# A change to a kernel

A Trainium2 kernel in raw Bass. Each change is traced through the code before it is run; then its result is given, and at the end why.

## The inputs

From the reference program:

~~~python
D_MODEL = 1024
BATCH = 1
SEQ = 256
DEPTH = 1
N_MIXERS = 4
HEAD_DIM = 64
N_Q_HEADS = D_MODEL // HEAD_DIM
N_KV_HEADS = 4
GQA_GROUP = N_Q_HEADS // N_KV_HEADS
ATTN_Q_DIM = N_Q_HEADS * HEAD_DIM
ATTN_KV_DIM = N_KV_HEADS * HEAD_DIM
ATTN_IN_DIM = ATTN_Q_DIM + 2 * ATTN_KV_DIM
SWA_WINDOW = 128
SWA_BLOCK = 128
MOBA_BLOCK = 256
MOBA_TOP_K = 3
MOBA_Q_CHUNK = 64
GLA_HEADS = 4
GLA_KEY_DIM = D_MODEL // (2 * GLA_HEADS)
GLA_VAL_DIM = D_MODEL // GLA_HEADS
GLA_GATE_RANK = 16
GLA_GATE_TEMP = 16.0
GLA_IN_DIM = 2 * GLA_HEADS * GLA_KEY_DIM + 2 * GLA_HEADS * GLA_VAL_DIM + GLA_GATE_RANK
HGRN_EXPAND = 128
HGRN_HEADS = D_MODEL // HGRN_EXPAND
HGRN_KEY_DIM = HGRN_EXPAND
HGRN_VAL_DIM = D_MODEL // HGRN_HEADS
HGRN_IN_DIM = 4 * D_MODEL
LIN_CHUNK = 64
D_FF = ((8 * D_MODEL + 3 * 256 - 1) // (3 * 256)) * 256
RMS_EPS = 1e-6
DEPTH_2 = 2
N_EVEN = (DEPTH_2 + 1) // 2
N_ODD = DEPTH_2 // 2
A_WIDTH = D_MODEL // 2
A_HEADS = 4
A_HEAD_DIM = A_WIDTH // A_HEADS
C_NOPE = 64
def setup_inputs(seed=0):
    out = dict(first_inputs(seed))
    for name, value in second_inputs(seed + 1).items():
        if name != "x":
            out[name + "_2"] = value
    return out
def setup_inputs(seed=0):
    import zlib
    import numpy as np
    out = dict(_drawn_inputs(seed))
    spreads = {}
    factors = {'norm_mix': 3.932,
     'norm_ffn': 3.049,
     'ab_norm_2': 3.131,
     'ab_head_g_2': 8.0,
     'ab_v_g_2': 6.694,
     'ab_bs_2': 6.406,
     'c_norm_2': 8.0,
     'c_q_g_2': 8.0,
     'c_kv_g_2': 8.0,
     'ffn_norm_2': 2.67,
     'final_norm_2': 2.84}
    for name, (base, spread) in spreads.items():
        noise = np.random.default_rng([zlib.crc32(name.encode()), seed]).standard_normal(out[name].shape)
        drawn = base * np.exp(spread * noise) if base else spread * noise
        out[name] = __import__('jax').numpy.asarray(drawn.astype(out[name].dtype))
    for name, factor in factors.items():
        out[name] = (out[name] * factor).astype(out[name].dtype)
    return out
~~~

## The kernel

This version passes the check below. Parts that the changes do not touch are left out, as marked.

~~~python
import math
from contextlib import ExitStack
import concourse.bass as bass
from concourse import mybir
F32 = mybir.dt.float32
F32R = mybir.dt.float32r
I32 = mybir.dt.int32
ALU = mybir.AluOpType
ACT = mybir.ActivationFunctionType
AX = mybir.AxisListType.X
P = 128
SEQ = 256
NT = SEQ // P
DM = 1024
KT = DM // P
# ... lines 16 to 21 left out
CW = 256
N1 = FF1 // CW
N2 = FF2 // CW
# ... lines 25 to 37 left out
SLOTS = 4
SLOT = 2048
class Chunk:
    def __init__(self, index, slot, use, prev, shape):
        self.index, self.slot, self.use, self.prev, self.shape = index, slot, use, prev, shape
def weight_schedule():
# ... lines 44 to 48 left out
    def add(phase, shape, slot=None):
# ... lines 50 to 57 left out
    for _ in range(6):
        add("swa_in", (KT, CW))
    for _ in range(4):
        add("swa_out", (2, DM))
    up, spare, gate, down = [cycle[(at[0] + i) % SLOTS] for i in range(SLOTS)]
    add("ffn1", (KT, CW), up)
    add("ffn1", (KT, CW), spare)
    for _ in range(N1 - 2):
        add("ffn1", (KT, CW), gate)
        add("ffn1", (2, DM), down)
        add("ffn1", (KT, CW), up)
    add("ffn1", (KT, CW), gate)
    add("ffn1", (KT, CW), up)
    add("ffn1", (2, DM), down)
    add("ffn1", (2, DM), spare)
    cycle[:] = gate, up, spare, down
    at[0] = 0
    for i in range(13):
        if i == 3:
            at[0] += 1
        add("ab_in", (KT // 2, 2 * CW) if i < 4 else (KT, 16 if i == 4 else CW))
    for _ in range(4):
        add("ab_out", (2, DM))
    def squared_relu(phase):
        add(phase, (KT, CW))
        add(phase, (KT, CW))
        for _ in range(N2 - 2):
            add(phase, (2, DM))
            add(phase, (KT, CW))
# ... lines 87 to 89 left out
    for n in (KVL + CR, KVL + CR, QL, QL):
        add("c_in", (KT // 2, n))
# ... lines 92 to 99 left out
def build(nc, t_in, out):
# ... lines 101 to 103 left out
    with ctx:
        def sb(name, shape, dt=F32):
            return ctx.enter_context(nc.sbuf_tensor(name, shape, dt))
        w_raw = [sb(f"w_raw{s}", [P, SLOT]) for s in range(SLOTS)]
        w_hi = [sb(f"w_hi{s}", [P, SLOT], F32R) for s in range(SLOTS)]
        w_lo = [sb(f"w_lo{s}", [P, SLOT], F32R) for s in range(SLOTS)]
        def view(ring, ch):
            k, n = ch.shape
# ... lines 112 to 119 stand in the diff
        ident = sb("ident", [P, P])
        swap = sb("swap", [P, P])
        sel = sb("sel", [AH, AH, P])
        wsT = sb("wsT", [P, BG, P])
        bs_all = sb("bs_all", [P, BG, P])
        dist = sb("dist", [P, SWA_COLS])
        gain_cols = sb("gain_cols", [P, KT])
        ARENA = 13700
        arena = sb("arena", [P, ARENA])
        ssq = sb("ssq", [P, NT, 2])
        mean_sq = sb("mean_sq", [P, NT])
        rstd = sb("rstd", [P, NT])
        var = sb("var", [P, NT])
        rsq = sb("rsq", [P, NT])
        minus_half = sb("minus_half", [P, 16])
        one = sb("one", [AH, 1])
        sinks = sb("sinks", [P, NQH])
        pcols = sb("pcols", [P, 48])
        gate_b = sb("gate_b", [16, 1])
        pos_i = sb("pos_i", [P, NT], I32)
        pos_f = sb("pos_f", [P, NT])
        freq = sb("freq", [P, HALF])
        ang = sb("ang", [P, NT, HALF])
        turns = sb("turns", [P, NT, HALF])
        cosr = sb("cosr", [P, NT, HALF])
        cos = sb("cos", [P, NT, HALF])
        sin = sb("sin", [P, NT, HALF])
        used = [0]
        def take(parts, *shape):
            n = math.prod(shape)
            a = arena[0:parts, used[0]:used[0] + n]
            used[0] += n
            assert used[0] <= ARENA, used[0]
            if len(shape) == 1:
                return a
            names = "abcd"[:len(shape)]
            return a.rearrange(f"p ({' '.join(names)}) -> p {' '.join(names)}",
                               **{names[i]: shape[i] for i in range(len(shape))})
# ... lines 158 to 163 stand in the diff
        swa_v = take(P, NT, NKV * HD)
        swa_s = take(P, 3, 4, SWA_COLS + 2)
        SWA_PARTS = ((0, 1 + P), (1 + P, 2 + SWA_COLS))
        swa_pT = take(P, 2, 12, P)
        x_cols = swa_pT.rearrange("p a b c -> p (a b c)")[:, 0:KT * SEQ].rearrange("p (k t c) -> p k t c", k=KT, t=NT)
# ... lines 169 to 206 left out
        uT_hi = w_hi[plain_slot][:].rearrange("p (t k c) -> p t k c", t=NT, k=KT)
        uT_lo = w_lo[plain_slot][:].rearrange("p (t k c) -> p t k c", t=NT, k=KT)
# ... lines 209 to 249 left out
        psum = ctx.enter_context(nc.psum_tensor("bank", [P, 8, 512], F32))
        bank = [psum[:, i] for i in range(8)]
        S = {n: ctx.enter_context(nc.semaphore(n)) for n in (
            "hi_done lo_done mm_done acc_done head_loaded head3_loaded head4_loaded xq0_loaded xq1_loaded xq2_loaded xq3_loaded head_hi head_lo x0_loaded x1_loaded sinks_loaded small_loaded ws_loaded pos_loaded "
            "gain_loaded cgain_loaded consts_ready dist_step "
            "resid_ready ssq_ready rstd_ready xn_ready t_psum xTh_ready xTl_ready "
            "rope_angle rope_ready "
# ... lines 257 to 263 stand in the diff
            "qk_padded conv_begun conv_ready qk_ready v1_ready u_ready vb_ready sig_ready "
            "vb_sumsq vb_rstd vn_ready sp_psum sp_read nM_psum e_exp e_ready st_psum w_ready num_psum num_ready "
            "h_sumsq h_rstd hn_ready hT_psum ab_full ab_hi ab_lo pads_ready "
# ... lines 267 to 296 left out
        V_TILE = (5, 3)
        HALF_D = (slice(0, DM // 2), slice(DM // 2, DM))
        def half_turn(n, t, j):
# ... lines 300 to 305 stand in the diff
            return t, k, bank[LAT_BANK[i]][:, 0:(k.stop - k.start) * P].rearrange("p (k c) -> p k c", c=P)
        def mixed(ch, e, cols):
            return view(w_raw, ch).rearrange("p k (h e) -> p k h e", e=e)[:, :, :, cols]
# ... lines 309 to 332 left out
        def _(sp):
# ... lines 334 to 343 left out
            def load(ch, src, it=0, stride=0):
                if ch.prev is not None:
                    sp.wait_ge(S["lo_done"], ch.prev + 1 + it * stride)
                sp.dma_start(view(w_raw, ch), src).then_inc(loaded[ch.slot], 16)
# ... lines 348 to 355 left out
            for q, done in enumerate((S["head_loaded"], S["head1_loaded"], S["head2_loaded"], loaded[head[0].slot])):
                k = slice(2 * q, 2 * q + 2)
                sp.dma_start(x_cols[:, k], t_in["x_quarters"][q]).then_inc(S[f"xq{q}_loaded"], 16)
                if q:
                    sp.dma_start(view(w_raw, head[0])[:, k], w[5][:, k]).then_inc(done, 16)
            for half, done in enumerate((S["head3_loaded"], loaded[head[1].slot])):
                k = slice(4 * half, 4 * half + 4)
                sp.dma_start(view(w_raw, head[1])[:, k], w[4][:, k]).then_inc(done, 16)
            for t, done in enumerate((S["head4_loaded"], loaded[head[2].slot])):
                sp.dma_start(x_res[:, t], t_in["x"][0, t * P:(t + 1) * P]).then_inc(S[("x0_loaded", "x1_loaded")[t]], 16)
                k = slice(4 * t, 4 * t + 4)
                sp.dma_start(view(w_raw, head[2])[:, k], w[0][:, k]).then_inc(done, 16)
# ... lines 368 to 377 left out
            load(c[1], gu[:, :, N1])
# ... lines 379 to 433 left out
        def _(pool):
# ... lines 435 to 499 left out
            pool.wait_ge(S["mm_done"], sched["ab_in"][3].index + 1)
# ... lines 501 to 545 left out
        def _(act):
# ... lines 547 to 552 left out
            act.dma_start(view(w_raw, sched["swa_in"][0])[:, 0:2], t_in["swa_w_in_blocks"][5][:, 0:2]).then_inc(S["head_loaded"], 16)
            split = [0]
            def high(ch, it=0, stride=0):
                act.wait_ge(loaded[ch.slot], 16 * (ch.use + 1) + it * (16 if stride else 0))
                if ch.prev is not None:
                    act.wait_ge(S["mm_done"], ch.prev + 1 + it * stride)
                act.activation(view(w_hi, ch), view(w_raw, ch), ACT.Copy).then_inc(S["hi_done"], 1)
            def high_half(ch, half):
                if half == 0:
                    act.wait_ge(loaded[ch.slot], 16 * (ch.use + 1))
                    act.wait_ge(S["mm_done"], ch.prev + 1)
                ins = act.activation(view(w_hi, ch)[:, half], view(w_raw, ch)[:, half], ACT.Copy)
# ... lines 565 to 570 left out
            def sum_squares(n, t, js=(0, 1)):
                for j in js:
                    if n == 0:
                        act.wait_ge(S[("x0_loaded", "x1_loaded")[t]], 16)
                    elif n == 3:
                        act.wait_ge(S["xn_ready"], xn_turn(2, t, j))
                        act.activation(squares[:, t, HALF_D[j]], x_res[:, t, HALF_D[j]], ACT.Square, scale=DM ** -0.5,
# ... lines 578 to 583 left out
                    aside = (ab_junk if n == 2 else squares if n in UNSCALED else x_norm)[:, t, HALF_D[j]]
                    act.activation(aside, x_res[:, t, HALF_D[j]], ACT.Square, scale=DM ** -0.5,
                                   accum_out=ssq[:, t, j:j + 1]).then_inc(S["ssq_ready"], 1)
# ... lines 587 to 594 stand in the diff
                sum_squares(n, 1)
                transposed_high(use, 1)
                high_upto(then)
# ... lines 598 to 602 left out
            def head_x_high(q):
                act.wait_ge(S[f"xq{q}_loaded"], 16)
                for k in (2 * q, 2 * q + 1):
                    last = act.activation(xT_hi[:, :, k, :], x_cols[:, k], ACT.Copy, scale=gain_cols[:, k:k + 1])
                last.then_inc(S["xTh_ready"], 1)
            def head_high(ch, at, ready, done):
                act.wait_ge(ready, 16)
                act.activation(view(w_hi, ch)[:, at], view(w_raw, ch)[:, at], ACT.Copy).then_inc(done, 1)
            act.wait_ge(S["warm_ready"], 1)
            act.activation(cosr[:, 0, 0:NT], warm[:, 0:NT], ACT.Square)
# ... lines 613 to 624 left out
            act.wait_ge(S["mm_done"], c[0].index + 1)
            act.wait_ge(S["rstd_ready"], NT)
            for t in range(NT):
                last = act.activation(swa_v[:, t], bank[V_TILE[t]][:, 0:CW], ACT.Copy, scale=rstd[:, t:t + 1])
# ... lines 629 to 639 left out
            def swa_transposed(g, u):
# ... lines 641 to 643 left out
                act.activation(swa_pT[:, g % 2, 4 * u:4 * u + 4, :].rearrange("p a b -> p (a b)"),
                               bank[SWA_PT_BANK[g][u]][:], ACT.Copy).then_inc(S["swa_pt_ready"], 1)
            def swa_operand(g):
                act.wait_ge(S["swa_o_psum"], g + 1)
                act.activation(xT_hi[:, :, 2 * g:2 * g + 2, :], bank[3][:].rearrange("p (k t c) -> p t k c", t=NT, k=2),
                               ACT.Copy).then_inc(S["swa_oh_ready"], 1)
# ... lines 650 to 679 left out
            c = sched["ffn1"]
            enter(1, 1, c[3].index + 1)
            def silu_gate(ch, i, it=0):
# ... lines 683 to 688 stand in the diff
            def first_hidden_high(transposed, count, ready):
                act.wait_ge(S[transposed], count)
                act.activation(ff_hi[0][:], bank[2][:].rearrange("p (a b) -> p a b", a=2), ACT.Copy).then_inc(S[ready], 1)
            silu_gate(c[0], 0)
            high_upto(c[3].index + 1)
            first_hidden_high("ff1_t", 1, "ff1_hi")
            high_upto(c[4].index + 1)
            silu_gate(c[2], 1)
            high(c[5])
            high(c[6])
# ... lines 699 to 710 stand in the diff
                high(ch)
            silu_gate(c[-4], N1 - 1)
            split[0] = c[-1].index + 1
            high_upto(c[-1].index + 2)
            hidden_high(N1 - 1, buf=1)
            c = sched["ab_in"]
            def plain_high(t):
                for half in range(2):
                    act.wait_ge(S["t_psum"], 4 * (2 - 1) + 2 * t + half + 1)
                    act.activation(uT_hi[:, t, 4 * half:4 * half + 4, :].rearrange("p k c -> p (k c)"),
# ... lines 721 to 728 stand in the diff
                    act.activation(ab_v1[:, t, :, 0:AD], bank[4 + t][:].rearrange("p (a b) -> p a b", a=AH),
                                   ACT.Copy, scale=ab_rc[:, t:t + 1]).then_inc(S["v1_ready"], 1)
            def spatial_values():
                act.wait_ge(S["mm_done"], c[3].index + 1)
# ... lines 733 to 735 left out
            def token_factors():
                act.wait_ge(S["ab_rc_ready"], NT)
                for t in range(NT):
                    last = act.activation(ab_diag[:, t], ident[:], ACT.Copy, scale=ab_rc[:, t:t + 1])
# ... lines 740 to 759 left out
            act.wait_ge(S["mm_done"], c[4].index + 1)
# ... lines 761 to 765 left out
            for i in range(4):
                ch = c[5 + i]
                act.wait_ge(S["mm_done"], ch.index + 1)
                act.activation(ab_pad[:, 2 * i:2 * i + 2, 2:2 + SEQ], pairs(5 + i), ACT.Copy).then_inc(S["qk_padded"], 1)
                for f in range(2):
                    j = 8 * (CONV // 2) + 2 * i + f
                    last = act.activation(ab_cv[:, 2 * i + f], pairs(5 + i)[:, f], ACT.Copy, scale=pcols[:, j:j + 1])
# ... lines 773 to 778 left out
            def gating_u(i):
                ch = c[9 + i]
                act.wait_ge(S["mm_done"], ch.index + 1)
                act.activation(ab_u[:, 2 * i:2 * i + 2, :], pairs(9 + i), ACT.Gelu_apprx_tanh).then_inc(S["u_ready"], 1)
            def output_gate(i):
                ch = c[11 + i]
                act.wait_ge(S["mm_done"], ch.index + 1)
# ... lines 786 to 793 left out
            def numerators(h):
                for d in range(2):
                    act.wait_ge(S["num_psum"], 2 * h + d + 1)
                    act.activation(ab_num[:, d, h], bank[4 + d][:, 0:2 * (AD + 1)].rearrange("p (t v) -> p t v", t=NT),
                                   ACT.Copy).then_inc(S["num_ready"], 1)
            def full_high(j):
                act.wait_ge(S["ab_full"], j + 1)
                k = ab_slot[j]
                act.activation(xT_hi[:, :, k, :], ab_cv[:, j, :].rearrange("p (t c) -> p t c", t=NT),
                               ACT.Copy).then_inc(S["ab_hi"], 1)
            act.wait_ge(S["conv_ready"], 4)
            act.activation(ab_pad[:, :, 0:SEQ], ab_cv[:], ACT.Silu).then_inc(S["qk_ready"], 1)
# ... lines 806 to 832 left out
            def relu_square(f, ch, i, buf, it=0):
                act.wait_ge(S["mm_done"], ch.index + 1 + 4 * it)
                if not (f == 0 and i == 0):
                    act.wait_ge(S["ff2_lo"], N2 * f + i + 2 * it)
# ... lines 837 to 842 stand in the diff
                act.activation(ff_act[:], bank[0][:].rearrange("p (a b) -> p a b", a=2), ACT.Relu).then_inc(S["ff2_relu"], 1)
                first_hidden_high("ff2_t", f + 1, "ff2_hi")
                for t in range(NT):
                    sum_squares((4, 6)[f], t)
                high_upto(c[4].index + 1)
                relu_square(f, c[1], 1, 1)
                high_upto(c[5].index + 1)
                if f == 0:
                    act.wait_ge(S["rope_angle"], 1)
                    act.activation(sin[:], ang[:], ACT.Sin)
# ... lines 853 to 862 stand in the diff
                relu_square(f, c[-5], N2 - 2, 0)
                high_upto(c[-1].index + 2)
                relu_square(f, c[-3], N2 - 1, 1)
# ... lines 866 to 875 left out
            def latent_squares(i):
# ... lines 877 to 879 left out
                else:
                    act.wait_ge(S["mm_done"], sched["c_in"][(3, 1)[j]].index + 1)
# ... lines 882 to 884 left out
                act.activation(x_norm[:, t, a], bank[4 + 2 * t + 1 - j][:, 0:a.stop - a.start], ACT.Square,
                               scale=(QL, KVL)[j] ** -0.5, accum_out=c_ss[:, t, j:j + 1]).then_inc(S["c_ssq"], 1)
            def latent_high(i):
                act.wait_ge(S["c_t_psum"], i + 1)
                t, k, src = latent_psum(i)
                act.activation(xT_hi[:, t, k, :], src, ACT.Copy).then_inc(S["c_xh"], 1)
            def high_values(ch):
                act.wait_ge(loaded[ch.slot], 16 * (ch.use + 1))
                act.wait_ge(S["mm_done"], ch.prev + 1)
                act.activation(headed(value_part(w_hi, ch), CV), raw_values(ch), ACT.Copy).then_inc(S["c_vh"], 1)
            def high_keys(ch):
                act.activation(headed(nope_part(w_hi, ch), CN), raw_nope(ch), ACT.Copy).then_inc(S["hi_done"], 1)
                split[0] += 1
            def high_queries(ch):
                act.wait_ge(loaded[ch.slot], 16 * (ch.use + 1))
                act.wait_ge(S["mm_done"], ch.prev + 1)
                act.activation(headed(nope_part(w_hi, ch), CN), raw_nope(ch), ACT.Copy)
                act.activation(headed(rope_part(w_hi, ch), CR), raw_rope(ch), ACT.Copy).then_inc(S["hi_done"], 1)
                split[0] += 1
            def values(count, i, t):
                act.wait_ge(S["c_v_psum"], count)
                act.activation(c_v[:, t, i * 512:(i + 1) * 512], bank[V_BANK[i][t]][:], ACT.Copy).then_inc(S["c_v_ready"], 1)
            def query_tiles(n):
                act.wait_ge(S["c_qn_psum"], n + 1)
                act.activation(c_qn[:, 2 * n:2 * n + 2, :].rearrange("p a b -> p (a b)"), bank[QN_BANK[n]][:],
                               ACT.Copy, scale=-SCALE).then_inc(S["c_qn_ready"], 1)
            def rope_raw(j):
                act.wait_ge(S["mm_done"], sched["c_uq"][2 * j + 1].index + 1)
                act.activation(c_raw[:, j], bank[QR_BANK[j]][:], ACT.Copy).then_inc(S["c_raw_ready"], 1)
# ... lines 914 to 926 left out
            act.activation(c_cs.rearrange("p a b -> p (a b)"), bank[1][:], ACT.Copy, scale=-SCALE).then_inc(S["c_cs_ready"], 1)
# ... lines 928 to 940 left out
            act.activation(c_kr, bank[4][:, 0:SEQ], ACT.Copy).then_inc(S["c_krT_ready"], 1)
# ... lines 942 to 955 left out
            def denominators(n):
# ... lines 957 to 959 left out
                act.activation(c_R, bank[1][:], ACT.Copy).then_inc(S["c_R_ready"], 1)
            def output_high(n):
                act.wait_ge(S["c_of_ready"], n + 1)
                act.activation(xT_hi[:, :, 2 * n:2 * n + 2, :], features(c_of), ACT.Copy).then_inc(S["c_oh"], 1)
# ... lines 964 to 984 left out
        def _(dve):
# ... lines 986 to 992 left out
            def low(ch, it=0, stride=0):
                dve.wait_ge(S["hi_done"], ch.index + 1 + it * stride)
                dve.tensor_tensor(view(w_lo, ch), view(w_raw, ch), view(w_hi, ch).bitcast(F32),
                                  ALU.subtract).then_inc(S["lo_done"], 1)
            def low_half(ch, half):
                if half == 0:
                    dve.wait_ge(S["hi_done"], ch.index + 1)
                ins = dve.tensor_tensor(view(w_lo, ch)[:, half], view(w_raw, ch)[:, half],
                                        view(w_hi, ch)[:, half].bitcast(F32), ALU.subtract)
# ... lines 1002 to 1012 left out
                                             in1=gain[:, n % 2, d], op0=ALU.mult, op1=ALU.mult).then_inc(S["xn_ready"], 1)
            def transposed_low(n, t, halves=(0, 1)):
# ... lines 1015 to 1022 stand in the diff
                    d = HALF_D[j]
                    if (t, j) == (1, 1):
                        dve.wait_ge(S["mm_done"], sched[phase_of_norm[n]][-1].index + 1)
# ... lines 1026 to 1036 left out
            def enter(use, n, second, then):
                def part(half):
                    dve.wait_ge(S["hi_done"], second.index + 1)
                    k = slice(4 * half, 4 * half + 4)
                    return dve.tensor_tensor(view(w_lo, second)[:, k], view(w_raw, second)[:, k],
                                             view(w_hi, second)[:, k].bitcast(F32), ALU.subtract)
# ... lines 1043 to 1058 left out
            def enter_deferred(use, n, then, second=None):
                def part(half):
# ... lines 1061 to 1063 left out
                    return dve.tensor_tensor(view(w_lo, second)[:, k], view(w_raw, second)[:, k],
                                             view(w_hi, second)[:, k].bitcast(F32), ALU.subtract)
# ... lines 1066 to 1105 left out
            def head_x_low(q):
                dve.wait_ge(S["xTh_ready"], q + 1)
# ... lines 1108 to 1111 left out
            def head_low(ch, at, ready, count, done):
                dve.wait_ge(ready, count)
                dve.tensor_tensor(view(w_lo, ch)[:, at], view(w_raw, ch)[:, at], view(w_hi, ch)[:, at].bitcast(F32),
                                  ALU.subtract).then_inc(done, 1)
# ... lines 1116 to 1133 left out
            dve.wait_ge(S["mm_done"], c[1].index + 1)
# ... lines 1135 to 1142 left out
            def queries(i):
                dve.wait_ge(S["mm_done"], c[2 + i].index + 1)
# ... lines 1145 to 1161 left out
            def swa_maxima(g):
# ... lines 1163 to 1165 left out
                for t, (a, b) in enumerate(SWA_PARTS):
                    last = dve.tensor_reduce(swa_mx[:, t, hs], swa_s[:, g % 3, :, a:b], axis=AX, op=ALU.max)
# ... lines 1168 to 1177 left out
            def swa_operand(g):
                dve.wait_ge(S["swa_oh_ready"], g + 1)
                k = slice(2 * g, 2 * g + 2)
                dve.tensor_tensor(xT_lo[:, :, k, :], bank[3][:].rearrange("p (k t c) -> p t k c", t=NT, k=2),
                                  xT_hi[:, :, k, :].bitcast(F32), ALU.subtract).then_inc(S["swa_ol_ready"], 1)
# ... lines 1183 to 1214 left out
            swa_operand(3)
            low_upto(o[0].index + 1 + SLOTS)
            c = sched["ffn1"]
# ... lines 1218 to 1227 stand in the diff
                                  ff_hi[0][:].bitcast(F32), ALU.subtract).then_inc(S[ready], 1)
            enter(1, 1, c[1], c[3].index + 1)
            dve.wait_ge(S["ff1_sg"], 1)
            dve.wait_ge(S["mm_done"], c[1].index + 1)
            dve.tensor_tensor(ff_h[:], ff_act[:], bank[1][:].rearrange("p (a b) -> p a b", a=2),
                              ALU.mult).then_inc(S["ff1_h"], 1)
            first_hidden_low("ff1_hi", 1, "ff1_lo")
            low_upto(c[4].index + 1)
            low(c[5])
            low(c[6])
            hidden(c[4], 1)
# ... lines 1239 to 1251 stand in the diff
            low_upto(c[-1].index + 2)
            hidden(c[-3], N1 - 1, buf=1)
            c = sched["ab_in"]
# ... lines 1255 to 1262 left out
            def plain_low(t, halves=(0, 1)):
                for half in halves:
                    dve.wait_ge(S["ab_uh"], 2 * t + half + 1)
                    k = slice(4 * half, 4 * half + 4)
                    dve.tensor_tensor(uT_lo[:, t, k, :].rearrange("p k c -> p (k c)"), bank[2 * t + half][:],
                                      uT_hi[:, t, k, :].rearrange("p k c -> p (k c)").bitcast(F32),
                                      ALU.subtract).then_inc(S["ab_ul"], 1)
# ... lines 1270 to 1317 left out
            def gate_rows():
                dve.wait_ge(S["g_ln_ready"], 1)
                step(dve.scalar_tensor_tensor(out=g_w, in0=g4[:, 1:4:2, :], scalar=0.0, in1=g_w,
                                              op0=ALU.min, op1=ALU.subtract))
# ... lines 1322 to 1325 left out
                step(dve.tensor_tensor(g_am[:, 0:2], g4[:, 0:4:2, :], g_B, ALU.subtract))
# ... lines 1327 to 1343 left out
            dve.tensor_reduce(ab_ss[:], ab_sq[:], axis=AX, op=ALU.add).then_inc(S["vb_sumsq"], 1)
# ... lines 1345 to 1353 left out
            def full_low(j):
                dve.wait_ge(S["ab_hi"], j + 1)
                k = ab_slot[j]
                dve.tensor_tensor(xT_lo[:, :, k, :], ab_cv[:, j, :].rearrange("p (t c) -> p t c", t=NT),
                                  xT_hi[:, :, k, :].bitcast(F32), ALU.subtract).then_inc(S["ab_lo"], 1)
# ... lines 1359 to 1379 left out
            def sumsq_of_outputs(p):
# ... lines 1381 to 1400 left out
                dve.tensor_reduce(ab_ss[:, 4 * p:4 * p + 4], ab_sq[:, 4 * p:4 * p + 4], axis=AX,
# ... lines 1402 to 1435 left out
            def hidden2(f, i, buf, it=0):
                dve.wait_ge(S["ff2_relu"], N2 * f + i + 1 + 2 * it)
                dve.tensor_tensor(ff_h[:], ff_act[:], ff_act[:], ALU.mult).then_inc(S["ff2_h"], 1)
# ... lines 1439 to 1444 stand in the diff
                dve.tensor_tensor(ff_h[:], ff_act[:], ff_act[:], ALU.mult).then_inc(S["ff2_h"], 1)
                first_hidden_low("ff2_hi", N2 * f + 1, "ff2_lo")
                low_upto(c[4].index + 1)
                hidden2(f, 1, 1)
                low_upto(c[5].index + 1)
                squared_factor((4, 6)[f])
# ... lines 1451 to 1459 stand in the diff
                split[0] = c[-3].index + 1
                low_upto(c[-2].index + 1)
                hidden2(f, N2 - 2, 0)
                low_upto(c[-1].index + 2)
                hidden2(f, N2 - 1, 1)
# ... lines 1465 to 1493 left out
            def latent_low(i):
                dve.wait_ge(S["c_xh"], i + 1)
                t, k, src = latent_psum(i)
                dve.tensor_tensor(xT_lo[:, t, k, :], src, xT_hi[:, t, k, :].bitcast(F32), ALU.subtract).then_inc(S["c_xl"], 1)
            def rope_key(t):
# ... lines 1499 to 1505 left out
                dve.tensor_tensor(c_kr4[:, t, :, 0:HALF], c_krt[:, 0, t:t + 1].broadcast_to(four),
                                  c_krt[:, 1, t:t + 1].broadcast_to(four), ALU.subtract)
                dve.tensor_tensor(c_kr4[:, t, :, HALF:CR], c_krt[:, 2, t:t + 1].broadcast_to(four),
                                  c_krt[:, 3, t:t + 1].broadcast_to(four), ALU.add).then_inc(S["c_kr4_ready"], 1)
            def low_values(i):
                ch = sched["c_ukv"][i]
                dve.wait_ge(S["c_vh"], i + 1)
                dve.tensor_tensor(headed(value_part(w_lo, ch), CV), raw_values(ch), headed(value_part(w_hi, ch), CV).bitcast(F32),
                                  ALU.subtract).then_inc(S["c_vl"], 1)
            def low_keys(i):
                ch = sched["c_ukv"][i]
                dve.wait_ge(S["hi_done"], ch.index + 1)
                dve.tensor_tensor(headed(nope_part(w_lo, ch), CN), raw_nope(ch), headed(nope_part(w_hi, ch), CN).bitcast(F32),
                                  ALU.subtract).then_inc(S["lo_done"], 1)
                split[0] += 1
            def low_queries(ch):
                dve.wait_ge(S["hi_done"], ch.index + 1)
                dve.tensor_tensor(headed(nope_part(w_lo, ch), CN), raw_nope(ch), headed(nope_part(w_hi, ch), CN).bitcast(F32),
                                  ALU.subtract)
                dve.tensor_tensor(headed(rope_part(w_lo, ch), CR), raw_rope(ch), headed(rope_part(w_hi, ch), CR).bitcast(F32),
                                  ALU.subtract).then_inc(S["lo_done"], 1)
                split[0] += 1
            def key_tiles(i, m):
                if m == 0:
                    dve.wait_ge(S["c_k_psum"], i + 1)
                else:
                    dve.wait_ge(S["mm_done"], sched["c_ukv"][i].index + 1)
# ... lines 1533 to 1575 left out
            def maxima(p):
                dve.wait_ge(S["c_scores"], p + 1)
                b = score_bank(p, 0)
                dve.tensor_reduce(c_nm[:, p].rearrange("p e t -> p (e t)"), psum[:, b:b + 2].rearrange("p b (t k) -> p (b t) k", t=NT),
                                  axis=AX, op=ALU.min).then_inc(S["c_nmax"], 1)
# ... lines 1581 to 1584 left out
            def transposed_p(p):
# ... lines 1586 to 1588 left out
                dve.tensor_copy(c_pT[:, p % 2].rearrange("p e k c -> p e (k c)"), psum[:, 2:4]).then_inc(S["c_pt_ready"], 1)
# ... lines 1590 to 1595 left out
            def output_low(n):
                dve.wait_ge(S["c_oh"], n + 1)
                k = slice(2 * n, 2 * n + 2)
                dve.tensor_tensor(xT_lo[:, :, k, :], features(c_of), xT_hi[:, :, k, :].bitcast(F32),
                                  ALU.subtract).then_inc(S["c_ol"], 1)
# ... lines 1601 to 1629 left out
        def _(pe):
# ... lines 1631 to 1634 left out
            def arrived(ch, it=0, stride=0):
                pe.wait_ge(S["lo_done"], ch.index + 1 + it * stride)
            def feature_major(ch, dst, between=None):
                hi, lo = view(w_hi, ch), view(w_lo, ch)
                n = ch.shape[1]
                for f in range(max(1, n // P)):
                    w = min(n, P)
                    o = dst[0:w, f * SEQ:(f + 1) * SEQ].rearrange("p (t c) -> p t c", t=NT)
                    if f == 1 and between:
                        between()
                    for k in range(KT):
                        if ch.index in (1, 2) and f == 0 and k == KT // 2:
# ... lines 1647 to 1652 stand in the diff
                for t in ts:
                    for k in range(kts):
                        if low_count and k % 4 == 0:
# ... lines 1656 to 1659 left out
                        last = product(dst[t], xT_hi[:, t, k0 + k, :], xT_lo[:, t, k0 + k, :], hi[:, k, :], lo[:, k, :],
# ... lines 1661 to 1663 left out
                    if t == NT - 1:
                        last.then_inc(S["mm_done"], 1)
            def accumulate(ch, stat_hi, stat_lo, first=False, end=False, ts=(0, 1), js=(0, 1), phase_end=False, norm=None,
                           done=(1, 1)):
                hi, lo = view(w_hi, ch), view(w_lo, ch)
                for t in ts:
                    for j in js:
                        if norm and (t, j) == ((1, 0) if norm in UNSCALED else (1, 1)):
                            transpose_tile(0, norm)
                        for k in range(2):
                            last = product(bank[4 + 2 * t + j][:], stat_hi(t, k), stat_lo(t, k),
                                           hi[:, k, 512 * j:512 * j + 512], lo[:, k, 512 * j:512 * j + 512],
# ... lines 1676 to 1678 left out
                    if (t, j) == done:
                        last.then_inc(S["mm_done"], 1)
            def operand_out(ch, i, **more):
                arrived(ch)
                accumulate(ch, lambda t, k: xT_hi[:, t, 2 * i + k, :], lambda t, k: xT_lo[:, t, 2 * i + k, :], **more)
# ... lines 1684 to 1709 left out
            def whole(ch, dst, **more):
                arrived(ch)
                feature_major(ch, dst, **more)
            def hidden_transposes(ready, count, done):
                def blocks():
                    pe.wait_ge(S[ready], count)
                    for k in range(2):
                        for t in range(NT):
                            at = (NT * k + t) * P
                            last = pe.transpose(bank[2][:, at:at + P], ff_h[:, t, k * P:(k + 1) * P], ident[:])
# ... lines 1720 to 1733 left out
            def head_values(q):
# ... lines 1735 to 1739 left out
                hi, lo = view(w_hi, c[0]), view(w_lo, c[0])
# ... lines 1741 to 1747 left out
            last.then_inc(S["mm_done"], 1)
# ... lines 1749 to 1862 left out
            def down(ch, i, it=0, buf=0, **more):
                arrived(ch, it, 3)
                pe.wait_ge(S["ff1_lo"], i + 1 + it)
                accumulate(ch, lambda t, k: ff_hi[buf][:, k, t * P:(t + 1) * P],
                           lambda t, k: ff_lo[buf][:, k, t * P:(t + 1) * P], **more)
            def gate(ch, i, it=0, **more):
                arrived(ch, it, 3)
                pe.wait_ge(S["ff1_sg"], i + it)
                feature_major(ch, bank[0], **more)
            first, second = by_tile(c[0], halves(0)), by_tile(c[1], halves(1))
            first(0, low_count=4 + 1)
            second(0, at=((4, lambda: transpose_tile(1, 1, (0,))), (6, lambda: transpose_tile(1, 1, (1,)))))
            first(1, low_count=4 + 3)
            second(1)
# ... lines 1877 to 1892 stand in the diff
            down(c[-1], N1 - 1, buf=1, ts=(1,), end=True, phase_end=True, norm=3)
            c = sched["ab_in"]
            def projection(i):
                arrived(c[i])
                feature_major(c[i], bank[AB_BANK[i]])
            def plain_visit(i, t, low_count=None, at=()):
                if t == 0:
                    arrived(c[i])
                if low_count:
                    pe.wait_ge(S["ab_ul"], low_count)
                hi, lo = view(w_hi, c[i]), view(w_lo, c[i])
                half = i % 2
                for k in range(KT // 2):
# ... lines 1906 to 1908 left out
                    kt = KT // 2 * half + k
                    last = product(bank[4 + 2 * (i // 2) + t][:], uT_hi[:, t, kt, :], uT_lo[:, t, kt, :], hi[:, k, :], lo[:, k, :],
                                   half == 0 and k == 0, half == 1 and k == KT // 2 - 1)
                if t == NT - 1:
                    last.then_inc(S["mm_done"], 1)
# ... lines 1914 to 2025 left out
                    pe.wait_ge(S["ab_lo"], 8)
                operand_out(o[3], AB_OUT_ORDER[3], ts=(t,), end=True, phase_end=True, norm=4)
# ... lines 2028 to 2033 stand in the diff
                accumulate(ch, lambda t, k: ff_hi[buf][:, k, t * P:(t + 1) * P],
                           lambda t, k: ff_lo[buf][:, k, t * P:(t + 1) * P], **more)
            def squared_relu(f, use, n):
                c = sched[ffn_phases[f]]
# ... lines 2038 to 2051 stand in the diff
            squared_relu(0, 3, 4)
            c = sched["c_in"]
            def entry(part):
                def visit(t, low_count=None, at=()):
                    for i in range(2):
                        ch = c[2 * part + i]
                        if t == 0:
                            arrived(ch)
                        if low_count:
                            pe.wait_ge(S["xTl_ready"], low_count + i)
                        hi, lo = view(w_hi, ch), view(w_lo, ch)
                        o = bank[4 + 2 * t + part][:, 0:ch.shape[1]]
                        for k in range(4):
# ... lines 2065 to 2067 left out
                            last = product(o, xT_hi[:, t, 4 * i + k, :], xT_lo[:, t, 4 * i + k, :], hi[:, k, :], lo[:, k, :],
                                           i == 0 and k == 0, i == 1 and k == 3)
                        if t == NT - 1:
                            last.then_inc(S["mm_done"], 1)
# ... lines 2072 to 2087 left out
            def values(i, t):
# ... lines 2089 to 2091 left out
                hi, lo = value_part(w_hi, ch), value_part(w_lo, ch)
                for k in range(2):
                    last = product(bank[V_BANK[i][t]][:], xT_hi[:, t, 3 + k, :], xT_lo[:, t, 3 + k, :], hi[:, k], lo[:, k],
                                   k == 0, k == 1)
                last.then_inc(S["c_v_psum"], 1)
            def feature_tile(dst, hi, lo, tiles, j):
                for k in range(tiles.stop - tiles.start):
                    kk = tiles.start + k
                    last = product(dst.rearrange("p (t c) -> p t c", t=NT), hi[:, k, j * P:(j + 1) * P], lo[:, k, j * P:(j + 1) * P],
                                   xT_hi[:, :, kk, :], xT_lo[:, :, kk, :], k == 0, kk == tiles.stop - 1)
                return last
            def keys(i):
                ch = sched["c_ukv"][i]
                arrived(ch)
                hi, lo = nope_part(w_hi, ch), nope_part(w_lo, ch)
                for m in range(2):
                    for j in range(2):
                        last = feature_tile(bank[K_BANK[i][m]][:, j * SEQ:(j + 1) * SEQ], hi, lo, LAT_TILES[1], 2 * m + j)
                    last.then_inc(S["c_k_psum" if m == 0 else "mm_done"], 1)
            def queries(n):
                ch = sched["c_uq"][n]
                arrived(ch)
                hi, lo = nope_part(w_hi, ch), nope_part(w_lo, ch)
                for j in range(2):
                    last = feature_tile(bank[QN_BANK[n]][:, j * SEQ:(j + 1) * SEQ], hi, lo, LAT_TILES[0], j)
                last.then_inc(S["c_qn_psum"], 1)
                last = feature_tile(bank[QR_BANK[n // 2]][:, (n % 2) * SEQ:(n % 2 + 1) * SEQ], rope_part(w_hi, ch),
                                    rope_part(w_lo, ch), LAT_TILES[0], 0)
                last.then_inc(S["mm_done"], 1)
# ... lines 2121 to 2269 left out
~~~

## The check

Each version is built for the chip and then run in the instruction-level simulator with its race detector on. The run must end, and the outputs must be finite and agree with the reference within bounds. A version can fail by a data race, a semaphore race, a deadlock, NaN or inf, wrong values, a read of memory that it has not written, or a refusal by the build. The simulator fills memory that was never written with NaN and refuses most reads of bytes that still belong to an earlier tile.

## Change 1, to the kernel above

~~~diff
--- before.py
+++ after.py
@@ -112,8 +112,9 @@
             return ring[ch.slot][:, 0:k * n].rearrange("p (k n) -> p k n", k=k)
         x_res = sb("x_res", [P, NT, DM])
         x_norm = sb("x_norm", [P, NT, DM])
-        xT_hi = sb("xT_hi", [P, NT, KT, P], F32R)
-        xT_lo = sb("xT_lo", [P, NT, KT, P], F32R)
+        xT = sb("xT", [P, KT, 2, NT, P], F32R)
+        xT_hi = xT[:, :, 0].rearrange("p k t c -> p t k c")
+        xT_lo = xT[:, :, 1].rearrange("p k t c -> p t k c")
         gain = sb("gain", [P, 2, DM])
         ff_hi = [sb(f"ff_hi{i}", [P, 2, SEQ], F32R) for i in range(2)]
         ff_lo = [sb(f"ff_lo{i}", [P, 2, SEQ], F32R) for i in range(2)]
@@ -158,6 +159,7 @@
         ff_act = take(P, 2, SEQ)
         ff_h = take(P, 2, SEQ)
         squares = take(P, NT, DM)
+        ff_g = take(P, 2, SEQ)
         used[0] = 0
         swa_qT = take(P, 8, SEQ)
         swa_kT = take(P, NKV, SEQ)
@@ -257,7 +259,7 @@
             "act_chain dve_chain pool_chain ab_uh ab_ul ab_r2_ready ab_rc_ready ab_diag_ready ab_R_psum ab_scaled "
             "warm_ready gain_cols_loaded "
             "head1_loaded head2_loaded swa_rb_ready swa_R_psum swap_ready "
-            "ff1_sg ff1_h ff1_t ff1_hi ff1_lo ff2_t ff2_relu ff2_h ff2_hi ff2_lo "
+            "ff1_gs ff1_us ff2_sum ff1_sg ff1_h ff1_t ff1_hi ff1_lo ff2_t ff2_relu ff2_h ff2_hi ff2_lo "
             "swa_q_ready swa_k_ready swa_v_ready swa_scores swa_biased swa_nmax swa_probs swa_pt_psum "
             "swa_pt_ready swa_sinks_ready swa_normed swa_o_psum swa_oh_ready swa_ol_ready "
             "g_raw_ready g4_loaded g_abs_ready g_ln_ready g_rows_ready g_cols_psum g_cols_ready g_em_ready "
@@ -300,6 +302,10 @@
             return 2 * turn[n, t] - 1 + j
         def xn_turn(n, t, j):
             return 2 * xn_order.index((n, t)) + 1 + j - 2 * NT
+        def by_k(b):
+            return b.rearrange("p (k c) -> p k c", c=P)
+        def main_and_cross(b):
+            return psum[:, b:b + 2].rearrange("p f (s c) -> p f c s", s=2)
         def latent_psum(i):
             t, j = LATENTS[i]
             k = LAT_TILES[j]
@@ -587,8 +593,8 @@
             def transposed_high(n, t, halves=(0, 1)):
                 for half in halves:
                     act.wait_ge(S["t_psum"], 4 * (n - 1) + 2 * t + half + 1)
-                    act.activation(xT_hi[:, t, 4 * half:4 * half + 4, :].rearrange("p k c -> p (k c)"),
-                                   bank[2 * t + half][:], ACT.Copy).then_inc(S["xTh_ready"], 1)
+                    act.activation(xT_hi[:, t, 4 * half:4 * half + 4, :],
+                                   by_k(bank[2 * t + half]), ACT.Copy).then_inc(S["xTh_ready"], 1)
             def enter(use, n, then):
                 sum_squares(n, 0)
                 transposed_high(use, 0)
@@ -683,6 +689,9 @@
                 act.wait_ge(S["mm_done"], ch.index + 1 + 3 * it)
                 act.activation(ff_act[:], bank[0][:].rearrange("p (a b) -> p a b", a=2),
                                ACT.Silu).then_inc(S["ff1_sg"], 1)
+            def silu_of_sum(i, it=0):
+                act.wait_ge(S["ff1_gs"], i - 1 + it)
+                act.activation(ff_act[:], ff_g[:], ACT.Silu).then_inc(S["ff1_sg"], 1)
             def hidden_high(i, it=0, buf=0):
                 act.wait_ge(S["ff1_h"], i + 1 + it)
                 act.activation(ff_hi[buf][:], ff_h[:], ACT.Copy).then_inc(S["ff1_hi"], 1)
@@ -699,12 +708,12 @@
             hidden_high(1)
             high(c[7])
             with act.Fori(0, N1 - 4) as it:
-                silu_gate(c[5], 2, it)
+                silu_of_sum(2, it)
                 high(c[8], it, 3)
                 high(c[9], it, 3)
                 hidden_high(2, it)
                 high(c[10], it, 3)
-            silu_gate(c[-7], N1 - 2)
+            silu_of_sum(N1 - 2)
             high(c[-4])
             hidden_high(N1 - 2)
             for ch in c[-3:]:
@@ -721,8 +730,8 @@
                                    bank[2 * t + half][:], ACT.Copy).then_inc(S["ab_uh"], 1)
             def scaled_high(t, half):
                 act.wait_ge(S["ab_scaled"], 2 * t + half + 1)
-                act.activation(xT_hi[:, t, 4 * half:4 * half + 4, :].rearrange("p k c -> p (k c)"),
-                               bank[2 * t + half][:], ACT.Copy).then_inc(S["xTh_ready"], 1)
+                act.activation(xT_hi[:, t, 4 * half:4 * half + 4, :],
+                               by_k(bank[2 * t + half]), ACT.Copy).then_inc(S["xTh_ready"], 1)
             def mixing_values():
                 act.wait_ge(S["mm_done"], c[1].index + 1)
                 for t in range(NT):
@@ -837,6 +846,12 @@
                 act.activation(ff_act[:], bank[buf][:].rearrange("p (a b) -> p a b", a=2), ACT.Relu).then_inc(S["ff2_relu"], 1)
                 act.wait_ge(S["ff2_relu"], N2 * f + i + 1 + 2 * it)
                 act.activation(ff_hi[buf][:], ff_act[:], ACT.Square).then_inc(S["ff2_hi"], 1)
+            def relu_square_of_sum(f, i, buf, it=0):
+                act.wait_ge(S["ff2_sum"], (N2 - 4) * f + i - 1 + 2 * it)
+                act.wait_ge(S["ff2_lo"], N2 * f + i + 2 * it)
+                act.activation(ff_act[:], ff_g[:], ACT.Relu).then_inc(S["ff2_relu"], 1)
+                act.wait_ge(S["ff2_relu"], N2 * f + i + 1 + 2 * it)
+                act.activation(ff_hi[buf][:], ff_act[:], ACT.Square).then_inc(S["ff2_hi"], 1)
             def squared_relu(f, after):
                 c = sched[ffn_phases[f]]
                 act.wait_ge(S["mm_done"], c[0].index + 1)
@@ -853,10 +868,10 @@
                     act.activation(cos[:], cosr[:], ACT.Sin).then_inc(S["rope_ready"], 1)
                 with act.Fori(0, N2 // 2 - 2) as it:
                     high(c[6], it, 4)
-                    relu_square(f, c[3], 2, 0, it)
+                    relu_square_of_sum(f, 2, 0, it)
                     high(c[7], it, 4)
                     high(c[8], it, 4)
-                    relu_square(f, c[5], 3, 1, it)
+                    relu_square_of_sum(f, 3, 1, it)
                     high(c[9], it, 4)
                 split[0] = c[-3].index + 1
                 high_upto(c[-2].index + 1)
@@ -1015,8 +1030,7 @@
                 for half in halves:
                     dve.wait_ge(S["xTh_ready"], 4 * n + 2 * t + half + 1)
                     k = slice(4 * half, 4 * half + 4)
-                    dve.tensor_tensor(xT_lo[:, t, k, :].rearrange("p k c -> p (k c)"), bank[2 * t + half][:],
-                                      xT_hi[:, t, k, :].rearrange("p k c -> p (k c)").bitcast(F32),
+                    dve.tensor_tensor(xT_lo[:, t, k, :], by_k(bank[2 * t + half]), xT_hi[:, t, k, :].bitcast(F32),
                                       ALU.subtract).then_inc(S["xTl_ready"], 1)
             def add_residual(n, t, js=(0, 1)):
                 for j in js:
@@ -1218,10 +1232,21 @@
             def hidden(ch, i, it=0, buf=0):
                 dve.wait_ge(S["ff1_sg"], i + 1 + it)
                 dve.wait_ge(S["mm_done"], ch.index + 1 + 3 * it)
-                dve.tensor_tensor(ff_h[:], ff_act[:], bank[1][:].rearrange("p (a b) -> p a b", a=2),
+                dve.tensor_tensor(ff_h[:], ff_act[:], bank[2][:].rearrange("p (a b) -> p a b", a=2),
                                   ALU.mult).then_inc(S["ff1_h"], 1)
                 dve.wait_ge(S["ff1_hi"], i + 1 + it)
                 dve.tensor_tensor(ff_lo[buf][:], ff_h[:], ff_hi[buf][:].bitcast(F32), ALU.subtract).then_inc(S["ff1_lo"], 1)
+            def gate_sum(ch, i, it=0):
+                dve.wait_ge(S["mm_done"], ch.index + 1 + 3 * it)
+                dve.tensor_reduce(ff_g[:], main_and_cross(0), axis=AX, op=ALU.add).then_inc(S["ff1_gs"], 1)
+            def hidden_of_sum(ch, i, it=0):
+                dve.wait_ge(S["ff1_sg"], i + 1 + it)
+                dve.wait_ge(S["mm_done"], ch.index + 1 + 3 * it)
+                dve.tensor_reduce(ff_g[:], main_and_cross(2), axis=AX, op=ALU.add).then_inc(S["ff1_us"], 1)
+                dve.wait_ge(S["ff1_us"], i - 1 + it)
+                dve.tensor_tensor(ff_h[:], ff_act[:], ff_g[:], ALU.mult).then_inc(S["ff1_h"], 1)
+                dve.wait_ge(S["ff1_hi"], i + 1 + it)
+                dve.tensor_tensor(ff_lo[0][:], ff_h[:], ff_hi[0][:].bitcast(F32), ALU.subtract).then_inc(S["ff1_lo"], 1)
             def first_hidden_low(high, count, ready):
                 dve.wait_ge(S[high], count)
                 dve.tensor_tensor(ff_lo[0][:], bank[2][:].rearrange("p (a b) -> p a b", a=2),
@@ -1239,13 +1264,15 @@
             low(c[7])
             with dve.Fori(0, N1 - 4) as it:
                 low(c[8], it, 3)
+                gate_sum(c[5], 2, it)
                 low(c[9], it, 3)
-                hidden(c[7], 2, it)
+                hidden_of_sum(c[7], 2, it)
                 low(c[10], it, 3)
             low(c[-4])
+            gate_sum(c[-7], N1 - 2)
             dve.wait_ge(S["gain_loaded"], 16 * 3)
             step(dve.tensor_tensor(both_gains, gain[:, 0], gain[:, 1], ALU.mult))
-            hidden(c[-5], N1 - 2)
+            hidden_of_sum(c[-5], N1 - 2)
             for ch in c[-3:]:
                 low(ch)
             split[0] = c[-1].index + 1
@@ -1439,6 +1466,9 @@
                 dve.wait_ge(S["ff2_h"], N2 * f + i + 1 + 2 * it)
                 dve.wait_ge(S["ff2_hi"], N2 * f + i + 1 + 2 * it)
                 dve.tensor_tensor(ff_lo[buf][:], ff_h[:], ff_hi[buf][:].bitcast(F32), ALU.subtract).then_inc(S["ff2_lo"], 1)
+            def up_sum(f, ch, i, it=0):
+                dve.wait_ge(S["mm_done"], ch.index + 1 + 4 * it)
+                dve.tensor_reduce(ff_g[:], main_and_cross(2 * (i % 2)), axis=AX, op=ALU.add).then_inc(S["ff2_sum"], 1)
             def squared_relu(f, after):
                 c = sched[ffn_phases[f]]
                 dve.wait_ge(S["ff2_relu"], N2 * f + 1)
@@ -1451,9 +1481,11 @@
                 if f == 0:
                     rope_angles()
                 with dve.Fori(0, N2 // 2 - 2) as it:
+                    up_sum(f, c[3], 2, it)
                     low(c[6], it, 4)
                     hidden2(f, 2, 0, it)
                     low(c[7], it, 4)
+                    up_sum(f, c[5], 3, it)
                     low(c[8], it, 4)
                     hidden2(f, 3, 1, it)
                     low(c[9], it, 4)
@@ -1647,6 +1679,15 @@
                             arrived(ch)
                         last = product(o, hi[:, k, f * w:(f + 1) * w], lo[:, k, f * w:(f + 1) * w],
                                        xT_hi[:, :, k, :], xT_lo[:, :, k, :], k == 0, k == KT - 1)
+                last.then_inc(S["mm_done"], 1)
+            def feature_stacked(ch, b):
+                hi, lo = view(w_hi, ch), view(w_lo, ch)
+                for f in range(2):
+                    for k in range(KT):
+                        pe.matmul(bank[b + f], hi[:, k, f * P:(f + 1) * P], xT[:, k].rearrange("p s t c -> p (s t c)"),
+                                  start=k == 0, stop=False)
+                        last = pe.matmul(bank[b + f][:, 0:SEQ], lo[:, k, f * P:(f + 1) * P],
+                                         xT[:, k, 0].rearrange("p t c -> p (t c)"), start=False, stop=k == KT - 1)
                 last.then_inc(S["mm_done"], 1)
             def token_major(ch, dst, kts=KT, k0=0, ts=(0, 1), tile0=None, low_count=None, at=()):
                 hi, lo = view(w_hi, ch), view(w_lo, ch)
@@ -1877,16 +1918,18 @@
             gate(c[2], 1, between=hidden_transposes("ff1_h", 1, "ff1_t"))
             down(c[3], 0, first=True)
             arrived(c[4])
-            feature_major(c[4], bank[1])
+            feature_major(c[4], bank[2])
             with pe.Fori(0, N1 - 3) as it:
-                gate(c[5], 2, it)
+                arrived(c[5], it, 3)
+                pe.wait_ge(S["ff1_sg"], 2 + it)
+                feature_stacked(c[5], 0)
                 down(c[6], 1, it)
                 arrived(c[7], it, 3)
-                feature_major(c[7], bank[1])
+                feature_stacked(c[7], 2)
             gate(c[-4], N1 - 1)
             arrived(c[-3])
             pe.wait_ge(S["ff1_h"], N1 - 1)
-            feature_major(c[-3], bank[1])
+            feature_major(c[-3], bank[2])
             down(c[-2], N1 - 2, ts=(0,))
             down(c[-1], N1 - 1, buf=1, ts=(0,), end=True, phase_end=True)
             down(c[-2], N1 - 2, ts=(1,))
@@ -2028,6 +2071,9 @@
             def up2(ch, buf, it=0):
                 arrived(ch, it, 4)
                 feature_major(ch, bank[buf])
+            def up2_stacked(ch, buf, it=0):
+                arrived(ch, it, 4)
+                feature_stacked(ch, 2 * buf)
             def down2(f, ch, i, buf, it=0, **more):
                 arrived(ch, it, 4)
                 pe.wait_ge(S["ff2_lo"], N2 * f + i + 1 + 2 * it)
@@ -2038,14 +2084,19 @@
                 enter(use, n, [by_tile(c[0], halves(0))])
                 whole(c[1], bank[1], between=hidden_transposes("ff2_h", N2 * f + 1, "ff2_t"))
                 down2(f, c[2], 0, 0, first=True)
-                up2(c[3], 0)
+                pe.wait_ge(S["ff2_relu"], N2 * f + 2)
+                up2_stacked(c[3], 0)
                 down2(f, c[4], 1, 1)
-                up2(c[5], 1)
-                with pe.Fori(0, N2 // 2 - 2) as it:
+                up2_stacked(c[5], 1)
+                with pe.Fori(0, N2 // 2 - 3) as it:
                     down2(f, c[6], 2, 0, it)
-                    up2(c[7], 0, it)
+                    up2_stacked(c[7], 0, it)
                     down2(f, c[8], 3, 1, it)
-                    up2(c[9], 1, it)
+                    up2_stacked(c[9], 1, it)
+                down2(f, c[-6], N2 - 4, 0)
+                up2(c[-5], 0)
+                down2(f, c[-4], N2 - 3, 1)
+                up2(c[-3], 1)
                 for t in range(NT):
                     down2(f, c[-2], N2 - 2, 0, ts=(t,))
                     down2(f, c[-1], N2 - 1, 1, ts=(t,), end=True, phase_end=True, norm=(5, None)[f])
~~~

### Trace

1. The hunks, in order.
- `xT` replaces `xT_hi` and `xT_lo`: same bytes, layout [P, KT, 2, NT, P], with two permuted views.
- `ff_g = take(P, 2, SEQ)`: 512 more floats in the first arena group.
- Semaphores `ff1_gs ff1_us ff2_sum`; helpers `by_k` and `main_and_cross`.
- ACT: `transposed_high` and `scaled_high` write 3-D views; `silu_of_sum` replaces `silu_gate` in the ffn1 loop and after it; `relu_square_of_sum` is used in the ffn2 loop.
- DVE: `transposed_low` gets 3-D views; `hidden` reads bank 2; `gate_sum`, `hidden_of_sum` and `up_sum` are added, with calls in the loops.
- PE: `feature_stacked` fills banks b and b+1. In ffn1 the gate goes to 0,1 and the up to 2,3. In ffn2 `2 * buf` gives 0,1 or 2,3; that loop is one trip shorter, with a tail.

2. Layout of `xT`. `xT[:, :, 0].rearrange("p k t c -> p t k c")` keeps the index order (t, k, c), so `xT_hi[:, t, k, :]` still names one [P, 128] tile. `(k c)` can no longer be merged because k steps 512 elements; the printed uses that merged it now use `by_k` on the PSUM side. `xT[:, k]` is contiguous over s, t, c: 2*2*128 = 512 columns, the moving maximum and one fp32 bank. Legal.

3. Arithmetic of `feature_stacked`. For each k, `hi` times [hi|lo] fills 512 columns and `lo` times x-hi adds into columns 0:256. Columns 0:256 hold hi·hi + lo·hi; columns 256:512 hold hi·lo. `start=k == 0` clears the bank's bits once, and the later matmuls accumulate in both halves. `main_and_cross` gives [P, 2, 256, 2] with s innermost, and the X reduce gives [P, 2, 256], the shape of `ff_g`. It is one PSUM input on the Vector engine with an SBUF output. The numbers are those of the three-term product.

4. Chunk numbering in ffn1 from `weight_schedule`: c[0], c[1], then triples gate, down, up: c[2], c[3], c[4]; c[5], c[6], c[7]; c[8], c[9], c[10]. D_FF is 2816; with FF1 equal to it, N1 = 11 (the line setting FF1 is left out), PE runs 8 trips and ACT and DVE run 7. c[-7] = c[26] and c[-5] = c[28] are then gate 9 and up 9, so the tail indices agree.

5. Do the new banks collide in ffn1? Bank 2 holds the first transposed hidden block, read by ACT and DVE. `down(c[3], 0)` waits `ff1_lo` >= 1, after `first_hidden_low`, so c[4] may fill bank 2. The first stacked gate waits `ff1_sg` >= 2, the end of the bank 0 read; bank 1 was read before `ff1_h` = 1, which the transposes waited for. At trip 1 the wait is `ff1_sg` >= 3, which follows `silu_of_sum` after `ff1_gs` >= 1, hence after the reduce of banks 0,1. Banks 2,3 are guarded by `ff1_lo` in `down`. These close.

6. `ff_g` reuse. The gate sum is written, ACT reads it, and `hidden_of_sum` waits `ff1_sg` >= 3 before overwriting it. `ff1_us` >= 1 covers the DVE read after write. The next gate sum comes after `ff1_hi` >= 3, which follows `ff1_h`. Which later tensors share the bytes at early dates depends partly on omitted lines; the printed waits show no overlap.

7. Can all queues advance at the first trip of the ffn1 loop? The ACT order is:
`high(c[7])`, then in the loop `silu_of_sum(2, it)`, `high(c[8], it, 3)`, `high(c[9], it, 3)`, `hidden_high(2, it)`, `high(c[10], it, 3)`.
With it = 0, `silu_of_sum` executes `act.wait_ge(S["ff1_gs"], i - 1 + it)`, a wait for 1. Only `gate_sum` increments `ff1_gs`.

8. The DVE order at the same trip is:
`low(c[7])`, then in the loop `low(c[8], it, 3)`, `gate_sum(c[5], 2, it)`, `low(c[9], it, 3)`, `hidden_of_sum(c[7], 2, it)`.
`low(c[8])` begins with `dve.wait_ge(S["hi_done"], ch.index + 1 + it * stride)`, that is c[8].index + 1. `gate_sum`, which would raise `ff1_gs` to 1, stands behind that wait in the same DVE stream.

9. Could `hi_done` already have reached c[8].index + 1? It counts one per chunk in chunk order. Before the loop the printed ACT calls are `high_upto(c[3].index + 1)`, `high_upto(c[4].index + 1)`, `high(c[5])`, `high(c[6])`, `high(c[7])`. That leaves the count at c[7].index + 1 = c[8].index. The missing increment is the `then_inc(S["hi_done"], 1)` of `high(c[8])`, which follows `silu_of_sum(2, 0)` on ACT. A count running ahead would have let `low` read an unwritten `w_hi` in the passing kernel, so no spare increment exists.

10. The cycle is therefore: ACT waits `ff1_gs` >= 1 from DVE's `gate_sum`; DVE waits `hi_done` from ACT's `high(c[8])`. Each producer stands behind its own engine's wait. In the earlier code `silu_gate(c[5], 2)` waited only on `mm_done` from PE, so ACT reached `high(c[8])` without DVE. PE completes c[5], c[6] and c[7], then stops at `arrived(c[8])`, which needs `lo_done`; it can release neither side.

11. The tail has the pair `low(c[-4])`, then `gate_sum(c[-7])`, against `silu_of_sum(N1 - 2)`, then `high(c[-4])`: the same cycle, never reached.

12. ffn2 order. DVE runs `up_sum(f, c[3], 2, it)` before `low(c[6])`, and `up_sum(f, c[5], 3, it)` before `low(c[8])`. ACT runs `high(c[6])`, then the relu of the sum, `high(c[7])`, `high(c[8])`, then the next relu. `up_sum` waits on PE alone, so this direction has no cycle. The second `up_sum` follows `hidden2(f, 2, 0)`, whose waits on `ff2_h` and `ff2_hi` come after ACT's read of `ff_g`. The PE tail c[-6] to c[-3] matches one removed trip.

13. Operands, shapes and arithmetic show no build fault, and the bank handovers hold. The first and certain fault is the wait cycle at trip 0 of the ffn1 loop, independent of timing. Forecast: the run stops in a deadlock, with ACT on `ff1_gs` and DVE on `hi_done`.

Verdict before the run: it deadlocks (chance of passing: 3 in 100).

### Result

The version deadlocked.

~~~text
DeadlockException: Deadlock detected!
simulate(): machine quiescent with 19 timeline(s) still parked — deadlock:
  core 0 I-1612: parked on SemWait { wait: SyncWait { sync_type: semaphore, id: 100, ant_name: Some("hi_done"), wait_mode: sem_ge_reg, wait_value: None, wait_reg: Some("DVE_tmp_1609") }, receive_overhead_ns: 7 }
  core 0 I-3282: parked on SemWait { wait: SyncWait { sync_type: semaphore, id: 101, ant_name: Some("lo_done"), wait_mode: sem_ge_reg, wait_value: None, wait_reg: Some("PE_tmp_3278") }, receive_overhead_ns: 12 }
  core 0 I-409: parked on SemWait { wait: SyncWait { sync_type: semaphore, id: 124, ant_name: Some("ssq_ready"), wait_mode: sem_ge_imm, wait_value: Some(10), wait_reg: None }, receive_overhead_ns: 35 }
[cut]
~~~

## Trying a fix

Steps 7 to 10 found this fault. I-1612, parked on `hi_done` through `DVE_tmp_1609`, fits `low(c[8])`; I-3282, parked on `lo_done` through `PE_tmp_3278`, fits step 10's `arrived`. With ACT's order kept, each `gate_sum` must precede the `low` that blocks it; step 11's tail pair needs the same swap.

~~~diff
--- before.py
+++ after.py
@@ -1264,11 +1264,11 @@
             low(c[7])
             with dve.Fori(0, N1 - 4) as it:
+                gate_sum(c[5], 2, it)
                 low(c[8], it, 3)
-                gate_sum(c[5], 2, it)
                 low(c[9], it, 3)
                 hidden_of_sum(c[7], 2, it)
                 low(c[10], it, 3)
+            gate_sum(c[-7], N1 - 2)
             low(c[-4])
-            gate_sum(c[-7], N1 - 2)
             dve.wait_ge(S["gain_loaded"], 16 * 3)
             step(dve.tensor_tensor(both_gains, gain[:, 0], gain[:, 1], ALU.mult))
~~~

`gate_sum` now waits only for a matmul that PE finishes unaided, so `ff1_gs` rises, ACT passes `silu_of_sum`, and `high` releases `low`. `ff1_gs` and `ff1_us` still reach `N1 - 3`, and the bank and `ff_g` handovers keep their waits. The main risk is a fault hidden behind the stop: a left-out arena tile sharing the bytes of `ff_g`. Passing is likely. Chance of passing: 77 in 100.

The patched version passed the check.

The pass confirms that the wait cycle is cured; the patched version was not run on a chip. No order beyond need is added: ACT already runs `silu_of_sum` before the `high` that each moved `low` awaits. No part of the change is given up. The tail swap was not tested alone, though its cycle stands in the code. ffn2 needs no mend, since `up_sum` already precedes its `low`.

## Why change 1 failed

The rule, from the code: two in-order engines must not each wait for an increment that stands behind the other's wait. Before the change `silu_gate(c[5], 2)` waited on PE's `mm_done` alone, and PE could raise it with what DVE had done before `low(c[8])`, so ACT reached `high(c[8])` and released that `low`. A chip would hang too; the Trainium skill, in "Debugging Trainium Hangs", lists unsatisfiable semaphore waits as a hang cause.

The trace in hindsight. The forecast before the first run was right, and steps 7 to 10 decided it by the real cause.

Step 11's second cycle, in the tail, is real in the code; no run reached it, and the patched version removes it as well. Step 4 rested on N1 = 11, which needs FF1, whose line is left out; the deadlock at trip 0 does not need that number. Step 6 left the arena overlap of `ff_g` open to omitted lines. The patched version's pass shows no fault there in the simulator, nor in the `xT` views, the 512-column matmuls, the bank handovers or the ffn2 order of step 12.

To carry over. When a step between two engines gains a third hand-off (here a DVE sum that ACT must wait for), write out both queues for the first trip and check that the new producer does not stand behind a wait whose increment can come only after the new consumer, on the consumer's engine or through another one. Check the copy of the pair after the loop in the same way.
